# A change to a kernel

A Trainium2 kernel in raw Bass. Each change is traced through the code before it is run; then its result is given, and at the end why.

## The inputs

From the reference program:

~~~python
D_MODEL = 1024
BATCH = 1
SEQ = 512
DEPTH = 1
N_META = 16
CHUNK = 128
PAD = CHUNK - N_META
RET_HEADS = 4
RET_DK = D_MODEL // RET_HEADS
RET_DV = 2 * RET_DK
SB_HEADS = D_MODEL // 64
SB_DH = 64
D_FF = -(-8 * D_MODEL // (3 * 256)) * 256
ROPE_BASE = 10000.0
NORM_EPS = 1e-6
GN_EPS = 1e-5
PROJ_SPLIT = (
    RET_HEADS * RET_DK,
    RET_HEADS * RET_DK,
    RET_HEADS * RET_DV,
    RET_HEADS * RET_DV,
    SB_HEADS * SB_DH,
    SB_HEADS * SB_DH,
    SB_HEADS * SB_DH,
    D_MODEL,
    D_MODEL,
)
PROJ_WIDTH = sum(PROJ_SPLIT)
HEAD_DIM = 64
MIX_WIDTH = D_MODEL
W_A = MIX_WIDTH // 2
W_B = MIX_WIDTH - W_A
N_HEADS_A = W_A // HEAD_DIM
N_HEADS_B = W_B // HEAD_DIM
CONV_A_WIDTH = 3
CONV_B_WIDTH = 31
IN_PROJ_WIDTH = 3 * W_A + 2 * W_B
D_FF_2 = ((8 * D_MODEL // 3 + 255) // 256) * 256
RMS_EPS = 1e-6
LN_EPS = 1e-5
_drawn_inputs = setup_inputs
def setup_inputs(seed=0):
    out = dict(first_inputs(seed))
    for name, value in second_inputs(seed + 1).items():
        if name != "x":
            out[name + "_2"] = value
    return out
def setup_inputs(seed=0):
    import zlib
    import numpy as np
    out = dict(_drawn_inputs(seed))
    spreads = {}
    factors = {'norm_mix_post': 2.669,
     'norm_ffn_pre': 2.716,
     'norm_ffn_post': 12.965,
     'conv_b_bias_2': 43.416,
     'ln_b_gain_2': 155.24,
     'ln_b_bias_2': 200.0,
     'pre_mix_norm_2': 4.566,
     'post_mix_norm_2': 15.38,
     'pre_ffn_norm_2': 3.675,
     'post_ffn_norm_2': 17.784,
     'meta_tokens_2': 2.678}
    for name, (base, spread) in spreads.items():
        noise = np.random.default_rng([zlib.crc32(name.encode()), seed]).standard_normal(out[name].shape)
        drawn = base * np.exp(spread * noise) if base else spread * noise
        out[name] = __import__('jax').numpy.asarray(drawn.astype(out[name].dtype))
    for name, factor in factors.items():
        out[name] = (out[name] * factor).astype(out[name].dtype)
    return out
~~~

## The kernel

This version passes the check below. Parts that the changes do not touch are left out, as marked.

~~~python
from contextlib import ExitStack
import numpy as np
import concourse.bass as bass
from concourse import mybir
F32 = mybir.dt.float32
F32R = mybir.dt.float32r
ACT = mybir.ActivationFunctionType
ALU = mybir.AluOpType
P = 128
D = 1024
DT = D // P
SEQ = 512
META = 16
FULL = META + SEQ
HALF = FULL // 2
X_PITCH = 576
# ... lines 17 to 22 left out
FF_PAIRS = D_FF // 256
# ... lines 24 to 31 left out
KEY_BANK = [0, 1, 2, 2]
KEY_COL = [0, 0, 0, 256]
PARTS = [(0, 0, 512), (1, 512, 384), (2, 896, 384)]
# ... lines 35 to 46 stand in the diff
def reach():
    last, far, s = {6: 3}, {}, 0
    for phase in ("ffn0", "ffn1", "ffn", "ffn", "ffn", "ffn9"):
        for j, bank in enumerate(FF_BANKS[phase]):
            far[phase, j] = min(far.get((phase, j), 99), s - last[bank] if bank in last else 6)
            last[bank] = s
# ... lines 53 to 55 left out
def plan():
    phases = [
# ... lines 58 to 63 left out
        ("gate_b", "PP"),
        ("heads", "PPPPPPRR" * 3),
        ("head_last", "PPPPPPPP"),
# ... lines 67 to 73 stand in the diff
        ("conv_b", "PPPP"),
        ("conv_a", "PPPPPP"),
# ... lines 76 to 82 stand in the diff
    ]
    start, u, s, turn = {}, 0, 0, 0
    for name, kinds in phases:
# ... lines 86 to 99 left out
class Early:
# ... lines 101 to 108 left out
    def add(self, k):
# ... lines 110 to 146 left out
class Steps:
    def __init__(self, sem, names):
        self.sem, self.names, self.n = sem, list(names), 0
        self.index = {x: k for k, x in enumerate(self.names)}
        assert len(self.index) == len(self.names)
    def at(self, name, i=0):
        return self.index[name] + 1 + len(self.names) * i
    def step(self, name):
        want = self.names[self.n % len(self.names)]
        assert name == want, (name, want)
        self.n += 1
        return self.sem, 1
def build(nc, units, xfm, meta2, consts, dec, vecs, out):
# ... lines 160 to 162 left out
    def sem(name):
        return ctx.enter_context(nc.semaphore(name))
    X_buf = sb("X_hi", [P, DT, X_PITCH], F32R, align=256)
    X_hi = X_buf[:, :, X_PITCH - FULL:]
    XM = X_buf[:, :, 0:MROWS]
    X_lo = sb("X_lo", [P, DT, X_PITCH], F32R, align=256)[:, :, X_PITCH - FULL:]
# ... lines 169 to 173 left out
    vec = sb("vec", [P, VEC_COLS])
# ... lines 175 to 219 left out
    gate = sb("gate", [P, DT, (RQ_W + 7) // 8], F32, head)
# ... lines 221 to 240 left out
    wx_raw = sb("wx_raw", [P, 3, UNIT // 4], where=raws)
    raws.close()
    sq = sb("sq", [P, 2, FULL])
# ... lines 244 to 250 left out
    gate_in = sb("gate_in", [P, 2, SEQ], F32, ffns)
# ... lines 252 to 261 left out
    t_raw = sb("t_raw", [P, 4, DT // 2, HT], F32, t_parts)
# ... lines 263 to 265 left out
    up_in = sb("up_in", [P, 2, SEQ], F32, ffns)
    T3_raw = up_in[:, :, :].rearrange("p a (b c) -> p (a b) c", b=2)
# ... lines 268 to 281 left out
    w_loaded = [sem("w_loaded0"), sem("w_loaded1")]
# ... lines 283 to 296 left out
    sq_done = sem("sq_done")
    sq_added = sem("sq_added")
    std_ready = sem("std_ready")
# ... lines 300 to 320 left out
    qk_act = Steps(sem("qk_act"), ["K_hi0", "K_hi1", "Q_hi"])
    mk_act = Steps(sem("mk_act"), ["m_abs", "m_exp", "m_ln", "m_hi", "am_exp", "am_hi"])
    mk_dve = Steps(sem("mk_dve"), ["m_sp", "m_lo", "am_lo"])
    mk_pe = Steps(sem("mk_pe"), ["m_scores", "m_rows", "y_meta"])
# ... lines 325 to 327 left out
    v_act = Steps(sem("v_act"), ["V_hi0", "VM_hi", "V_hi1"])
    v_dve = Steps(sem("v_dve"), ["V_lo0", "VM_lo"])
    hd_act = Steps(sem("hd_act"), ["abs1", "abs2", "abs0", "exp1", "exp0", "ln1", "ln0", "hi1", "hi0", "all_hi",
                                   "a_part1", "a_part2", "a_hi1", "a_part0", "a_hi0"])
    hd_dve = Steps(sem("hd_dve"), ["sp1", "sp2", "sp0", "sp_lo1", "sp_lo0", "all1", "all2", "all3", "all_lo", "a_lo1", "a_lo0"])
    hd_pe = Steps(sem("hd_pe"), ["scores", "logs1", "logs0"])
    t_act = Steps(sem("t_act"), ["RQ_hi0", "RQ_hi1", "RK_hi0", "RK_hi1"])
    t_dve = Steps(sem("t_dve"), ["q_cos", "q_sin", "q_r1", "q_r2", "q_lo",
                                 "k_cos", "k_sin", "k_r1", "k_r2", "k_lo", "k_meta"])
    r_act = Steps(sem("r_act"), ["S_hi", "SM_hi", "V_hi0", "V_hi1", "V_hi2", "V_hi3", "VM_hi",
# ... lines 338 to 340 left out
    r_dve = Steps(sem("r_dve"), ["S0", "S1", "S2", "S3", "SM", "S_lo", "SM_lo", "VM_lo",
# ... lines 342 to 344 left out
    r_pe = Steps(sem("r_pe"), ["scores", "v_half", "v_meta", "y", "mean", "var"])
# ... lines 346 to 352 left out
    f_act = Steps(sem("f_act"), ["sig0", "sig1", "M_hi"])
    f_dve = Steps(sem("f_dve"), ["act0", "act1", "prod", "M_lo"])
    g_dve = Steps(sem("g_dve"), ["g1", "g0"])
# ... lines 356 to 362 stand in the diff
    wx_hi_ready = sem("wx_hi_ready")
    wx_lo_ready = sem("wx_lo_ready")
    eps_ready = sem("eps_ready")
    eps_added = sem("eps_added")
    acc_zero = sem("acc_zero")
    ret_zero = sem("ret_zero")
    c_act = Steps(sem("c_act"), ["y_hi0", "y_hi1", "y_hi2", "y_hi3", "zsq0", "zsq1", "zsq2", "zsq3", "ln", "std",
# ... lines 370 to 372 left out
    c_dve = Steps(sem("c_dve"), ["pad", "glu0", "glu1", "glu2", "glu3", "u0", "u1"] + short + ["ya0", "ya1", "u2", "u3"]
# ... lines 374 to 376 left out
    c_pe = Steps(sem("c_pe"), [f"{x}{t}" for x in ("mean", "var") for t in range(2)])
# ... lines 378 to 387 left out
    def index7(n, k, c):
        return 2 * (PAIRS7 * n + k - FIRST7) + c
# ... lines 390 to 393 left out
    def late_half(x):
        return x[:, 0:DT // 2, META + HT:FULL]
# ... lines 396 to 410 left out
    def as_f32(ap):
        return ap.bitcast(F32)
    def scaled(n):
        return DT * (n - (n > 2) - (n > 6))
    def g_col(name, k):
        o = VEC[name] + k
        return vec[:, o:o + 1]
    def loop(eng, n, body, peel=0):
        for i in range(peel):
            body(i)
        if peel == n:
            return
        with eng.Fori(peel, n) as i:
            body(i)
    block = ctx.enter_context(nc.Block())
    @block.sync
    def _(sync):
        for n in range(4):
            sync.dma_start(h[:, 2 * n:2 * n + 2, :].rearrange("p a b -> p (a b)"),
                           xfm[:, 2 * FULL * n:2 * FULL * (n + 1)]).then_inc(x_in[n], 16)
            if n == 0:
                sync.dma_start(vec[:, :], vecs).then_inc(vec_in, 16)
# ... lines 433 to 437 left out
        def load(u, slot, less):
# ... lines 439 to 443 left out
            sync.dma_start(w_raw[slot][:, :], units[bass.ds(u, 1), :, :].rearrange("a p c -> (a p) c"))\
                .then_inc(w_loaded[slot], 16)
# ... lines 446 to 449 left out
        def loads(first, last, less=0):
# ... lines 451 to 488 left out
    def _(pool):
        nc.gpsimd.memset(ones[:, :], 1.0).then_inc(ones_ready, 1)
        pool.wait_ge(x_lo_ready, DT)
        for r in range(2):
            other = slice(SB_DH * (1 - r), SB_DH * (2 - r))
            for n, x in enumerate((K_hi, K_lo)):
                if r or n:
                    pool.wait_ge(keys_padded, 2 * r + n)
                nc.gpsimd.memset(as_f32(x[other, :, r, :]), 0.0).then_inc(keys_padded, 1)
        for n, x in enumerate((VM_hi[MROWS:P, :, :], VM_lo[MROWS:P, :, :], m_hi[MROWS:P, :], m_lo[MROWS:P, :])):
            pool.wait_ge(keys_padded, 4 + n)
            nc.gpsimd.memset(as_f32(x), 0.0).then_inc(keys_padded, 1)
# ... lines 501 to 505 left out
        for x in (RVM_hi, RVM_lo, SM_hi, SM_lo):
            nc.gpsimd.memset(as_f32(x[:, :]), 0.0).then_inc(ret_zero, 1)
        for n in range(2):
            if n:
                for u in range(*ADDED):
                    pool.wait_ge(w_neg_ready, u - ADDED[0] + 1)
# ... lines 512 to 517 stand in the diff
                q = quarters(w_raw[slot])
                pool.wait_ge(w_loaded[slot], 16 * (at.loads(j) + 1))
                if not (type(idx) is int and idx == 0):
                    pool.wait_ge(wx_lo_ready, idx)
                nc.gpsimd.tensor_tensor(wx_raw[:, 1, :], q[:, 0, :], q[:, 2, :], ALU.add).then_inc(*wx_first.step("s3"))
                pool.wait_ge(wx_first.sem, wx_first.at("s3", idx))
# ... lines 524 to 534 stand in the diff
            at = Place("ffn9" + tag)
            first_sums(at, 0, index7(n, FF_PAIRS - 1, 0))
            first_sums(at, 1, index7(n, FF_PAIRS - 1, 1))
    @block.tensor
    def _(pe):
        def mm3(dst, w2, x2, first, last, sig=None):
            nc.tensor.matmul(dst, w2[0], x2[0], start=first, stop=False, skip_group_check=True)
            nc.tensor.matmul(dst, w2[0], x2[1], start=False, stop=False, skip_group_check=True)
            m = nc.tensor.matmul(dst, w2[1], x2[0], start=False, stop=last, skip_group_check=True)
# ... lines 544 to 552 left out
        def take(at, s, after_wide=None):
# ... lines 554 to 557 left out
        def unit(at, j, s, kind, width, x, cs=None, ready=None, after_wide=False, together=2):
            weights_ready(at, j)
            w = [ring3(r[at.ring(j)], kind) for r in (w_hi, w_lo)]
            tiles = {"P": 8, "R": 4, "E": 4, "D": 2}[kind]
# ... lines 562 to 581 left out
        def sums(n, width, ks=range(DT)):
            if n and ks[0] == 0:
                pe.wait_ge(std_ready, 2 * n - 1)
# ... lines 585 to 591 left out
        def post_sums(n, first):
            own = (DT - 2, DT - 1) if n % 2 else (DT - 1,)
            pe.wait_ge(std_ready, 2 * n - 1)
# ... lines 595 to 601 left out
        def half(n, at, j, s, kind, x, c, part):
            a, b = COLUMNS[part]
            w = [ring3(r[at.ring(j)], kind) for r in (w_hi, w_lo)]
            tiles = {"P": 8, "R": 4, "E": 4, "D": 2}[kind]
            for k in range(tiles):
                last = k == tiles - 1
                mm3(psum[:, Early(n).bank(s + c, part), 0:b - a], [y[:, k, c * P:(c + 1) * P] for y in w], x(k, a, b),
                    k == 0, last, (strip_done if part else half_done, 1) if last else None)
        def half_sums(n, part):
            e, cols = Early(n), TOKENS[part]
            dst = psum[:, e.sums(part), 0:cols.stop - cols.start]
            if part == 0:
                pe.wait_ge(std_ready, 2 * n - 1)
                pe.wait_ge(sq_added, DT * n + e.first - 1)
                pe.wait_ge(sq_half_added, e.add(DT - 3))
# ... lines 617 to 629 left out
        def first_sums():
            for k, src in ((DT - 3, normed[:, 0, :]), (DT - 1, sq[:, (DT - 1) % 2, :])):
                pe.wait_ge(*((sq_done, DT) if k == DT - 1 else (sq_added, DT - 2)))
                for hf, (a, b) in enumerate(((0, HALF), (HALF, FULL))):
                    m = nc.tensor.matmul(psum[:, 6 + hf, 0:HALF], ones[:, :], src[:, a:b], start=k < DT - 1,
                                         stop=k == DT - 1, skip_group_check=True)
                m.then_inc(sq_added, 1)
# ... lines 637 to 646 left out
        def value_strip(at, j, s, half, meta):
# ... lines 648 to 658 left out
            if half == 0:
                rows = meta.stop - meta.start
# ... lines 661 to 666 left out
        def key_strip(at, j, s, ready=None, first=False):
# ... lines 668 to 670 left out
            for k in range(DT):
                if ready:
                    pe.wait_ge(*ready(k))
                last = k == DT - 1
# ... lines 675 to 797 left out
        at = Place("quad_start")
# ... lines 799 to 810 left out
        at = Place("quad_end").four()
        pe.wait_ge(strip_free, at.strip(0))
        unit(at, 0, 0, "D", SEQ, seq_of(Y_hi, Y_lo), None, counted(y_lo_ready, 2 * QUADS - 2), False, 3)
        def gates(phase):
            at = Place(phase)
            for j in range(2):
                unit(at, j, 2 * j, "P", SEQ, from_x)
# ... lines 818 to 887 left out
        at = Place("head0")
# ... lines 889 to 908 left out
        def ffn(tag, n):
            def up_first(at):
# ... lines 911 to 914 left out
                for part, (a, b) in enumerate(COLUMNS):
                    for k in range(DT):
# ... lines 917 to 920 left out
                        last = k == DT - 1
# ... lines 922 to 930 left out
            def whole(at, j, s):
                unit(at, j, s, "P", SEQ, from_x)
            def down(at, j, s, i):
                pe.wait_ge(f_dve.sem, f_dve.at("M_lo", i))
                m = seq_of(*(x[:, :, :, :].rearrange("p a b c -> p (a b) c") for x in (M_hi, M_lo)))
                for c in range(2):
                    unit(at, j + c, s + 4 * c, "E", SEQ, m)
            def seven(at, j, s, idx, first=False):
# ... lines 939 to 941 left out
                slot = at.ring(j)
                own = [quarters(w) for w in (w_hi[slot], w_lo[slot])]
                added_to = [wx_hi[slot], wx_lo[slot]]
                early, late = slice(META, META + HT), slice(META + HT, FULL)
                r1, r3 = (psum[:, at.bank(s), HT * i:HT * (i + 1)] for i in range(2))
                r4, r2 = (psum[:, at.bank(s + i), 0:HT] for i in (1, 2))
                def product(dst, ws, q, x, first, last, sig):
                    for k in range(DT // 2):
                        mm3(dst, [w[:, q, k * P:(k + 1) * P] for w in ws], x(k), first and k == 0,
                            last and k == DT // 2 - 1, sig if k == DT // 2 - 1 else None)
                def own_x(lower, cols):
                    return lambda k: split(X_hi, X_lo, ALL, lower + k, cols)
                def sum_x(t):
                    return lambda k: split(T_hi, T_lo, ALL, t, k, ALL)
                half = DT // 2
# ... lines 957 to 967 stand in the diff
                pe.wait_ge(c7_dve.sem, c7_dve.at("u2", idx))
                product(r1, own, 1, own_x(half, early), False, True, (strip_done, 1))
                pe.wait_ge(c7_dve.sem, c7_dve.at("u3", idx))
                product(r4, own, 3, sum_x(2), False, True, (strip_done, 1))
# ... lines 972 to 978 stand in the diff
                seven(at, 5, 17, index7(n, k + 1, 1))
# ... lines 980 to 990 stand in the diff
            down(at, 4, 12, base + FF_PAIRS - 2)
            post = 4 * n + 3
            at = Place("ffn_end" + tag, depth=6)
            pe.wait_ge(f_dve.sem, f_dve.at("M_lo", base + FF_PAIRS - 1))
# ... lines 995 to 1026 left out
        at = Place("conv_b")
# ... lines 1028 to 1032 left out
        pe.wait_ge(std_ready, 2 * 3 + 2)
# ... lines 1034 to 1047 left out
        at = Place("conv_a")
# ... lines 1049 to 1051 left out
        at = Place("w_out2_a").eight()
# ... lines 1053 to 1067 left out
        at = Place("w_out2_b").eight()
# ... lines 1069 to 1081 left out
    def _(act):
        def a(out_, in_, f, **kw):
            return nc.scalar.activation(out_, in_, f, **kw)
        def split_hi(at, j):
            act.wait_ge(w_loaded[at.ring(j)], 16 * (at.loads(j) + 1))
            u = at.unit(j)
            if type(u) is int and added(u + 2):
                a(w_lo[at.ring(j)][:, :], w_raw[at.ring(j)][:, :], ACT.Copy, scale=-1.0).then_inc(w_neg_ready, 1)
            a(place_of(at.unit(j) + 2, at.ring(j))[0], w_raw[at.ring(j)][:, :], ACT.Copy).then_inc(w_hi_ready, 1)
        def strips(at, s, n=1):
            act.wait_ge(strip_done, at.strip(s) + n)
# ... lines 1093 to 1232 left out
        at = Place("quad_start")
# ... lines 1234 to 1250 left out
        at = Place("quad_end")
        strips(at, 7)
        split_hi(at, 0)
        def gates(phase):
            use("sigmoid")
            act.wait_ge(strip_free, START[phase][1])
            at = Place(phase)
            for m in range(DT):
                if m >= 2:
                    act.wait_ge(gate_used, m - 1)
                if m < 4:
                    a(sig[:, m % 2, 0:SEQ], logit[:, m, :], ACT.Sigmoid).then_inc(logit_gate, 1)
                    continue
                strips(at, m - 4)
                a(sig[:, m % 2, 0:SEQ], strip_view(at.bank(m - 4), SEQ), ACT.Sigmoid).then_inc(strip_free, 1)
                if m % 2:
                    split_hi(at, m // 2 - 2)
# ... lines 1268 to 1334 left out
        at = Place("head0")
# ... lines 1336 to 1343 left out
        at = Place("head_out")
        for k in range(DT):
            act.wait_ge(mixed, k + 1)
            a(X_hi[:, k, META:FULL], acc[:, k, :], ACT.Copy).then_inc(m_split_hi, 1)
# ... lines 1348 to 1354 left out
        def half_square(n, k, part, at):
# ... lines 1356 to 1360 left out
            if part == 0 and k - 2 >= e.first:
                act.wait_ge(sq_half_added, e.add(k - 2))
# ... lines 1363 to 1383 left out
        at = Place("w_out")
# ... lines 1385 to 1402 left out
        def pre_ffn(n, gain, at):
# ... lines 1404 to 1407 left out
        def ffn(tag, n):
            def sigmoids(at, s, i):
                for c in range(2):
                    act.wait_ge(strip_free, at.strip(s + c) + 1)
                    a(silu_a[:, c, :], gate_in[:, c, :], ACT.Sigmoid).then_inc(*f_act.step(f"sig{c}"))
            def hidden(i, dst):
                act.wait_ge(f_dve.sem, f_dve.at("prod", i))
                a(dst, silu_a[:, :, :], ACT.Copy).then_inc(*f_act.step("M_hi"))
            def slot(n):
                return M_hi[:, n % 2, :, :]
            def sums_hi(at, j, idx):
                act.wait_ge(wx_second.sem, wx_second.at("s4", idx))
                a(wx_hi[at.ring(j)][:, :, :], wx_raw[:, :, :], ACT.Copy).then_inc(wx_hi_ready, 1)
            def wholes(at):
# ... lines 1422 to 1445 stand in the diff
                a(dst[:, 0, 0:HT], r1, ACT.Copy).then_inc(*c7_act.step("a"))
                if between:
                    between()
                strips(at, s)
                act.wait_ge(c7_dve.sem, c7_dve.at("u2", idx))
                a(dst[:, 0, 0:HT], r1, ACT.Copy).then_inc(strip_free, 1)
            def gate(at, s, k, between):
                act.wait_ge(f_dve.sem, f_dve.at("act1", base + k - 1))
                takes(at, s, index7(n, k, 0), gate_in, between)
            def gated(k):
# ... lines 1456 to 1461 stand in the diff
                split_hi(at, -1)
                gate(at, 0, k, lambda: hidden(base + k - 1, slot(up_next)))
                strips(at, 2)
                sums_hi(at, 0, index7(n, k + 1, 0))
                split_hi(at, 0)
                takes(at, 3, index7(n, k, 1), up_in, lambda: gated(k))
# ... lines 1468 to 1470 left out
                else:
                    sums_hi(at, 1, index7(n, k + 1, 1))
                    split_hi(at, 1)
                gate(at, 6, k + 1, lambda: hidden(base + k, slot(up_next + 1)))
                strips(at, 8)
# ... lines 1476 to 1489 stand in the diff
                strips(at, 11)
                split_hi(at, 3)
                hidden(base + k + 1, last_hidden(wx_hi, at.ring(0)))
# ... lines 1493 to 1497 left out
            base = FF_PAIRS * n
            use("sigmoid")
# ... lines 1500 to 1506 stand in the diff
            use("ln, exp")
            for k in range(2):
# ... lines 1509 to 1518 left out
        at = Place("ffn_end")
# ... lines 1520 to 1537 left out
        def conv_hi(k, part):
            cols = slice(HALF, FULL) if part else slice(0, HALF)
            act.wait_ge(*((norm_scaled, scaled(4) + k + 1) if part else (scaled_pre, k + 1)))
            a(X_hi[:, k, cols], normed[:, k % 2, cols], ACT.Copy).then_inc(x_hi_ready if part else x_hi_pre, 1)
# ... lines 1542 to 1561 left out
        at = Place("conv_b")
        def take(at, s, n, f, dst, free=None):
# ... lines 1564 to 1578 left out
        at = Place("conv_a")
        for half in range(2):
# ... lines 1581 to 1588 left out
        at = Place("w_out2_a").eight()
# ... lines 1590 to 1601 left out
        a(std[:, 0:SEQ], psum[:, VAR_BANK, :], ACT.Ln, scale=1.0 / WB, bias=g_col("ln_eps", 0)).then_inc(*c_act.step("ln"))
# ... lines 1603 to 1619 left out
        at = Place("w_out2_b")
# ... lines 1621 to 1648 left out
    def _(dve):
        v = nc.vector
        def split_lo(at, j):
            dve.wait_ge(w_hi_ready, at.unit(j) + 3)
            hi, lo = place_of(at.unit(j) + 2, at.ring(j))
            v.tensor_tensor(lo, w_raw[at.ring(j)][:, :], as_f32(hi), ALU.subtract).then_inc(w_lo_ready, 1)
        def strips(at, s, n=1):
            dve.wait_ge(strip_done, at.strip(s) + n)
# ... lines 1657 to 1665 left out
        def stt(out_, in0, scalar, in1, op0, op1):
            return v.scalar_tensor_tensor(out=out_, in0=in0, scalar=scalar, in1=in1, op0=op0, op1=op1)
# ... lines 1668 to 1682 left out
        def norm_add(n, p, gain, then=None):
# ... lines 1684 to 1717 left out
        def half_strip(n, at, k, part, copy=False):
# ... lines 1719 to 1724 left out
            ins = v.tensor_copy(dst, src) if copy else v.tensor_tensor(dst, dst, src, ALU.add)
# ... lines 1726 to 1730 left out
        def add_halves(n, gain, part, then, ks=range(DT)):
# ... lines 1732 to 1830 left out
        def key_lo(t, at, s, p):
            for r in range(2):
                own = slice(SB_DH * r, SB_DH * (r + 1))
                dve.wait_ge(qk_act.sem, qk_act.at(f"K_hi{r}", p))
                ins = v.tensor_tensor(wide(K_lo[own, t, r, :]), strip_view(at.bank(s), FULL)[own],
# ... lines 1836 to 1852 left out
        def value_lo(at, half, i):
            dve.wait_ge(v_act.sem, v_act.at(f"V_hi{half}", i))
            blocks = (slice(None), slice(4 * half, 4 * half + 4), slice(0, 3, 2), slice(None))
            ins = v.tensor_tensor(V_lo[blocks],
# ... lines 1857 to 1871 left out
        def add_up(dst, at, s, ms, norm=None):
# ... lines 1873 to 1939 left out
        at = Place("quad_start")
# ... lines 1941 to 1952 left out
        at = Place("quad_end").four()
# ... lines 1954 to 1957 left out
        def gates(phase, use_gate):
            at = Place(phase)
            for m in range(DT):
                if m < 4:
                    dve.wait_ge(logit_gate, m + 1)
                else:
                    dve.wait_ge(strip_free, at.strip(m - 4) + 1)
                use_gate(m, sig[:, m % 2, 0:SEQ])
                if m in (5, 7):
                    split_lo(at, m // 2 - 2)
# ... lines 1968 to 2000 left out
        def head_body(at, i, has_next):
# ... lines 2002 to 2042 left out
            for e in range(1, 4):
# ... lines 2044 to 2046 left out
                v.tensor_tensor(squares[0], squares[0], squares[e], ALU.add).then_inc(*r_dve.step(f"sqs{e}"))
# ... lines 2048 to 2075 left out
            else:
                for n in range(3):
# ... lines 2078 to 2082 left out
                    for m in ms:
                        dve.wait_ge(gate_used, DT + m + 1)
                        v.tensor_tensor(acc[:, m, :], acc[:, m, :], ret[:, m, :], ALU.add).then_inc(premixed, 1)
                    split_lo(at, 5 + n)
        at = Place("head0")
# ... lines 2088 to 2102 left out
        at = Place("head_out").four()
# ... lines 2104 to 2107 left out
        for m in range(DT):
# ... lines 2109 to 2115 left out
            v.tensor_tensor(acc[:, m, :], acc[:, m, :], ret[:, m, :], ALU.add).then_inc(mixed, 1)
# ... lines 2117 to 2136 left out
        def ffn(tag, n):
            def gates_in(at, s):
                for c in range(2):
                    strips(at, s + c)
                    v.tensor_tensor(gate_in[:, c, :], strip_view(at.bank(s + c), SEQ), std[:, 0:SEQ], ALU.mult)\
                        .then_inc(strip_free, 1)
            def gates(i):
                for c in range(2):
                    dve.wait_ge(f_act.sem, f_act.at(f"sig{c}", i))
                    v.tensor_tensor(silu_a[:, c, :], silu_a[:, c, :], gate_in[:, c, :], ALU.mult)\
                        .then_inc(*f_dve.step(f"act{c}"))
            def ups(at, s, i):
                for c in range(2):
                    strips(at, s + c)
                    dve.wait_ge(f_dve.sem, f_dve.at(f"act{c}", i))
                    v.tensor_tensor(silu_a[:, c, :], silu_a[:, c, :], strip_view(at.bank(s + c), SEQ), ALU.mult)\
                        .then_inc(strip_free, 1)
                dve.wait_ge(strip_free, at.strip(s + 1) + 1)
                v.tensor_copy(silu_a[:, 0, 0:1], silu_a[:, 0, 0:1]).then_inc(*f_dve.step("prod"))
            def hidden_lo(i, hi, lo):
                dve.wait_ge(f_act.sem, f_act.at("M_hi", i))
                v.tensor_tensor(lo, silu_a[:, :, :], as_f32(hi), ALU.subtract).then_inc(*f_dve.step("M_lo"))
            def slot(n):
                return M_hi[:, n % 2, :, :], M_lo[:, n % 2, :, :]
            def sums_of(at, j, idx):
                q = quarters(w_raw[at.ring(j)])
                dve.wait_ge(wx_first.sem, wx_first.at("s1", idx))
                v.tensor_tensor(wx_raw[:, 0, :], q[:, 0, :], q[:, 2, :], ALU.add).then_inc(*wx_second.step("s2"))
                dve.wait_ge(wx_second.sem, wx_second.at("s2", idx))
                v.tensor_tensor(wx_raw[:, 2, :], q[:, 1, :], wx_raw[:, 0, :], ALU.add).then_inc(*wx_second.step("s4"))
            def sums_lo(at, j, idx):
                dve.wait_ge(wx_hi_ready, idx + 1)
                v.tensor_tensor(wx_lo[at.ring(j)][:, :, :], wx_raw[:, :, :], as_f32(wx_hi[at.ring(j)][:, :, :]), ALU.subtract)\
# ... lines 2170 to 2227 stand in the diff
                    .then_inc(*c7_dve.step("u2"))
                dve.wait_ge(c7_pe.sem, c7_pe.at("P7", idx))
                dve.wait_ge(c7_dve.sem, c7_dve.at("u2", idx))
                v.tensor_tensor(dst[:, 1, HT:SEQ], dst[:, 0, HT:SEQ], psum[:, at.bank(s + 1), 0:HT], ALU.add)\
                    .then_inc(*c7_dve.step("u3"))
            def corner22(at, s, idx, dst):
                dve.wait_ge(c7_pe.sem, c7_pe.at("P5", idx))
                dve.wait_ge(c7_dve.sem, c7_dve.at("u3", idx))
                stt(dst[:, 1, HT:SEQ], psum[:, at.bank(s + 2), 0:HT], -1.0, dst[:, 1, HT:SEQ], ALU.mult, ALU.subtract)\
                    .then_inc(*c7_dve.step("c22"))
# ... lines 2238 to 2247 left out
            def deviate(at, s, k, c):
                dve.wait_ge(strip_free, at.strip(s + 2 - c) + 1)
                if c:
                    dve.wait_ge(c7_dve.sem, c7_dve.at("c22", index7(n, k, 0)))
                v.tensor_tensor(gate_in[:, c, :], gate_in[:, c, :], std[:, 0:SEQ], ALU.mult)\
                    .then_inc(*g_dve.step(f"g{c}"))
            def gated(k):
                for c in (1, 0):
                    dve.wait_ge(f_act.sem, f_act.at(f"sig{1 - c}", base + k))
                    v.tensor_tensor(silu_a[:, c, :], silu_a[:, c, :], gate_in[:, c, :], ALU.mult)\
                        .then_inc(*f_dve.step(f"act{1 - c}"))
            def gate_corners(at, s, k):
                corner21(at, s, gate_in)
                deviate(at, s, k, 1)
                corner12(at, s, gate_in)
                deviate(at, s, k, 0)
            def prod(at, s, k):
                corner21(at, s, up_in)
                corner12(at, s, up_in)
                dve.wait_ge(strip_free, at.strip(s + 2) + 1)
                dve.wait_ge(c7_dve.sem, c7_dve.at("c22", index7(n, k, 1)))
                dve.wait_ge(f_dve.sem, f_dve.at("act1", base + k))
                v.tensor_tensor(silu_a[:, :, :], silu_a[:, :, :], up_in[:, :, :], ALU.mult)\
                    .then_inc(*f_dve.step("prod"))
            def pair_and_gate(at, k, up_next, down_next):
# ... lines 2273 to 2283 left out
                corner22(at, 3, u, up_in)
                gated(k)
                if not down_next:
                    sums_of(at, 1, index7(n, k + 1, 1))
                prod(at, 3, k)
                if not down_next:
                    sums_lo(at, 1, index7(n, k + 1, 1))
                chain(at, 6, g2, gate_in)
                split_lo(at, 1)
# ... lines 2293 to 2317 stand in the diff
                chain(at, 9, u2, up_in)
                split_lo(at, 2)
                corner22(at, 9, u2, up_in)
                gated(k + 1)
                prod(at, 9, k + 1)
                split_lo(at, 3)
                hidden_lo(base + k + 1, *(last_hidden(x, at.ring(0)) for x in (wx_hi, wx_lo)))
                add_down(at, 12, range(4))
                split_lo(at, 4)
                add_down(at, 12, range(4, DT))
                if not n:
                    split_lo(at, 5)
            base = FF_PAIRS * n
            at = Place("ffn0" + tag, depth=6)
            dve.wait_ge(std_ready, 2 * (4 * n + 2) + 2)
# ... lines 2333 to 2341 stand in the diff
            add_up(acc, at, 0, range(2), post)
            for k in range(2, DT):
                half_strip(post, at, k, 0)
# ... lines 2345 to 2354 left out
        def conv_split(part, ks):
# ... lines 2356 to 2358 left out
            dve.wait_ge(*((std_ready, 10) if part else (std_pre, 2)))
            for k in range(ks.start, ks.stop + 1):
# ... lines 2361 to 2365 left out
                if k > ks.start:
                    dve.wait_ge(hi, earlier + k)
                    v.tensor_tensor(X_lo[:, k - 1, cols], normed[:, (k - 1) % 2, cols], as_f32(X_hi[:, k - 1, cols]),
                                    ALU.subtract).then_inc(lo, 1)
# ... lines 2370 to 2383 left out
        def taps(n):
            for _ in range(n):
# ... lines 2386 to 2389 left out
                if k == 0:
                    ins = v.tensor_scalar(z[:, t, :], shifted, w, g_col("conv_b_bias", t), ALU.mult, ALU.add)
                else:
                    dve.wait_ge(conv_step, TAP_ORDER.index((t, k - 1)) + 1)
                    ins = stt(z[:, t, :], shifted, w, z[:, t, :], ALU.mult, ALU.add)
                ins.then_inc(conv_step, 1)
# ... lines 2396 to 2405 left out
        def short_conv(half):
# ... lines 2407 to 2411 left out
            for k in range(TAPS_A):
                for c in range(2):
# ... lines 2414 to 2417 left out
                    if k == 0:
                        ins = v.tensor_scalar(c_in[:, c, 0:SEQ], shifted, w, None, ALU.mult)
                    else:
                        ins = stt(c_in[:, c, 0:SEQ], shifted, w, c_in[:, c, 0:SEQ], ALU.mult, ALU.add)
                    ins.then_inc(*c_dve.step(name))
# ... lines 2423 to 2461 left out
        for t in range(CT):
            stt(z[:, t, :], psum[:, MEAN_BANK, :], -1.0 / WB, z[:, t, :], ALU.mult, ALU.add).then_inc(*c_dve.step(f"zc{t}"))
# ... lines 2464 to 2481 left out
        at = Place("w_out2_b").eight()
# ... lines 2483 to 2508 left out
VEC, VEC_COLS = {}, 0
# ... lines 2510 to 2513 left out
    VEC[_name] = VEC_COLS
# ... lines 2515 to 2519 left out
    half = RET_DK // 2
# ... lines 2521 to 2543 left out
def lay_out(inp):
# ... lines 2545 to 2555 left out
    rq, rk, rv, rg, sq, sk, sv, ga, gb = np.cumsum([0, 1024, 1024, 2048, 2048, 1024, 1024, 1024, 1024])
# ... lines 2557 to 2574 left out
    def ffn(g, go, u, uo, d):
        r = []
        for k in range(FF_PAIRS):
            of = P_unit if k < FIRST7 else Q_unit
            r.append(of(g, go + 256 * k))
            last = k == FF_PAIRS - 1
# ... lines 2581 to 2604 left out
    rows = np.arange(P)[:, None]
# ... lines 2606 to 2629 left out
~~~

## The check

Each version is built for the chip and then run in the instruction-level simulator with its race detector on. The run must end, and the outputs must be finite and agree with the reference within bounds. A version can fail by a data race, a semaphore race, a deadlock, NaN or inf, wrong values, a read of memory that it has not written, or a refusal by the build. The simulator fills memory that was never written with NaN and refuses most reads of bytes that still belong to an earlier tile.

## Change 1, to the kernel above

~~~diff
--- before.py
+++ after.py
@@ -35,12 +35,12 @@
 BLOCKED = -(2.0 ** 100)
 RQ_W = 4 * (SEQ + FULL + 2 * META)
 STRIPS = {"P": 2, "R": 4, "E": 4, "D": 8, "S": 3}
-FIRST7 = 3
+FIRST7 = 2
 PAIRS7 = FF_PAIRS - FIRST7
 HT = SEQ // 2
 FF_BANKS = {
     "ffn0": (4, 5, 0, 1),
-    "ffn1": (2, 3, 6, 4, 5, 0, 1, 2, 3, 6, 4, 5, 0, 3, 1, 2),
+    "ffn1": (2, 3, 6, 4, 5, 0, 1, 2, 3, 6, 4, 5, 0, 1, 3, 2, 6, 0),
     "ffn": tuple((j + 3) % 7 for j in range(20)),
     "ffn9": tuple((j + 3) % 7 for j in range(20)),
 }
@@ -67,7 +67,7 @@
         ("head_out", "RR"),
         ("w_out", "P" * 4),
         ("ffn0", "PP"),
-        ("ffn1", "PPPEEP"),
+        ("ffn1", "PPSEES"),
         ("ffn", "SSSEES" * 3),
         ("ffn9", "SSSSEE"),
         ("ffn_end", "D"),
@@ -76,7 +76,7 @@
         ("w_out2_a", "RR"),
         ("w_out2_b", "RR"),
         ("ffn0_2", "PP"),
-        ("ffn1_2", "PPPEEP"),
+        ("ffn1_2", "PPSEES"),
         ("ffn_2", "SSSEES" * 3),
         ("ffn9_2", "SSSSEE"),
         ("ffn_end_2", "D"),
@@ -356,7 +356,8 @@
     c7_pe = Steps(sem("c7_pe"), ["P6", "P7", "P5"])
     c7_act = Steps(sem("c7_act"), ["a"])
     c7_dve = Steps(sem("c7_dve"), ["u2", "u3", "c22"])
-    t_sums = Steps(sem("t_sums"), ["b12", "t1", "t2", "t4", "t3", "t1_lo", "t2_lo", "t4_lo", "t3_lo"])
+    t_sums = Steps(sem("t_sums"), ["b12", "b11", "t1", "b22", "t3", "t2", "b21", "t4"])
+    t_low = Steps(sem("t_low"), ["t1_lo", "t2_lo", "t4_lo", "t3_lo"])
     t_high = Steps(sem("t_high"), ["t1_hi", "t2_hi", "t4_hi", "t3_hi"])
     wx_first = Steps(sem("wx_first"), ["s3", "s1"])
     wx_second = Steps(sem("wx_second"), ["s2", "s4"])
@@ -512,6 +513,26 @@
                     pool.dma_start(as_f32(w_lo[u % 2][:, :]), w_raw[u % 2][:, :], accum_op=ALU.add)\
                         .then_inc(w_lo_added[u % 2], 16)
             pool.wait_ge(post_done, (2 * n + 1) * DT)
+            gain = VEC["pre_ffn" + ("2" if n else "")]
+            half = DT // 2
+            def quarter(name, dst, below, late):
+                rows = slice(half * below, half * (below + 1))
+                of_rows = vec[:, gain + half * below:gain + half * (below + 1)].unsqueeze(2).broadcast_to([P, half, HT])
+                nc.gpsimd.tensor_tensor(dst, h[:, rows, META + HT * late:META + HT * (late + 1)], of_rows, ALU.mult)\
+                    .then_inc(*t_sums.step(name))
+                pool.wait_ge(t_sums.sem, t_sums.at(name, n))
+            def joined(name, dst, a, b, op):
+                nc.gpsimd.tensor_tensor(dst, a, b, op).then_inc(*t_sums.step(name))
+                pool.wait_ge(t_sums.sem, t_sums.at(name, n))
+            b12, t1, t2, t4 = (t_raw[:, x, :, :] for x in range(4))
+            quarter("b12", b12, 0, 1)
+            quarter("b11", t1, 0, 0)
+            joined("t1", t1, t1, b12, ALU.subtract)
+            quarter("b22", t2, 1, 1)
+            joined("t3", T3_raw, t2, b12, ALU.subtract)
+            joined("t2", t2, t2, t1, ALU.add)
+            quarter("b21", t4, 1, 0)
+            joined("t4", t4, t4, t2, ALU.subtract)
             nc.gpsimd.memset(acc[:, :, :], 0.0).then_inc(acc_zero, 1)
             def first_sums(at, j, idx):
                 slot = at.ring(j)
@@ -524,11 +545,11 @@
                 nc.gpsimd.tensor_tensor(q[:, 2, :], q[:, 2, :], q[:, 3, :], ALU.add).then_inc(*wx_first.step("s1"))
             tag = "_2" if n else ""
             at = Place("ffn1" + tag)
-            first_sums(at, 4, index7(n, FIRST7, 0))
-            first_sums(at, 5, index7(n, FIRST7, 1))
+            for j, (k, c) in ((0, (2, 0)), (3, (2, 1)), (4, (3, 0)), (5, (3, 1))):
+                first_sums(at, j, index7(n, k, c))
             def period(i):
                 at = Place("ffn" + tag, i, 6, 20, 2)
-                k = FIRST7 + 2 * i
+                k = 3 + 2 * i
                 for j, (kk, c) in ((0, (1, 0)), (3, (1, 1)), (4, (2, 0)), (5, (2, 1))):
                     first_sums(at, j, index7(n, k + kk, c))
             loop(pool, 3, period)
@@ -957,11 +978,11 @@
                 taken(0)
                 product(r1, own, 0, own_x(0, early), True, False, None)
                 if first:
-                    pe.wait_ge(t_sums.sem, t_sums.at("t4_lo", n))
+                    pe.wait_ge(t_low.sem, t_low.at("t4_lo", n))
                 product(r3, added_to, 0, sum_x(1), False, True, c7_pe.step("P6"))
                 taken(1)
                 if first:
-                    pe.wait_ge(t_sums.sem, t_sums.at("t3_lo", n))
+                    pe.wait_ge(t_low.sem, t_low.at("t3_lo", n))
                 product(r4, added_to, 1, own_x(0, late), True, False, c7_pe.step("P7"))
                 taken(2)
                 product(r2, own, 2, sum_x(0), True, False, c7_pe.step("P5"))
@@ -972,7 +993,7 @@
                 pe.wait_ge(c7_dve.sem, c7_dve.at("c22", idx))
                 product(r2, added_to, 2, own_x(half, late), False, True, (strip_done, 1))
             def period(at, k):
-                seven(at, 0, 0, index7(n, k, 0), True)
+                seven(at, 0, 0, index7(n, k, 0))
                 seven(at, 1, 3, index7(n, k, 1))
                 seven(at, 2, 6, index7(n, k + 1, 0))
                 down(at, 3, 9, base + k)
@@ -980,11 +1001,12 @@
             base = FF_PAIRS * n
             up_first(Place("ffn0" + tag, depth=6))
             at = Place("ffn1" + tag, depth=7)
-            for j in range(3):
+            for j in range(2):
                 whole(at, j, 2 * j)
-            down(at, 3, 6, base + 1)
-            whole(at, 5, 14)
-            loop(pe, 3, lambda i: period(Place("ffn" + tag, i, 6, 20, 7), FIRST7 + 2 * i))
+            seven(at, 2, 4, index7(n, 2, 0), True)
+            down(at, 3, 7, base + 1)
+            seven(at, 5, 15, index7(n, 2, 1))
+            loop(pe, 3, lambda i: period(Place("ffn" + tag, i, 6, 20, 7), 3 + 2 * i))
             at = Place("ffn9" + tag, depth=7)
             for j in range(4):
                 seven(at, j, 3 * j, index7(n, FF_PAIRS - 2 + j // 2, j % 2))
@@ -1422,24 +1444,18 @@
                 for t, (name, scale) in enumerate((("t1", 1.0), ("t2", -1.0), ("t4", -1.0))):
                     act.wait_ge(t_sums.sem, t_sums.at(name, n))
                     a(T_hi[:, t, :, :], t_raw[:, t + 1, :, :], ACT.Copy, scale=scale).then_inc(*t_high.step(f"{name}_hi"))
-                    if t == 1:
-                        strips(at, 1)
-                        split_hi(at, 0)
                 sigmoids(at, 0, base + 1)
+                strips(at, 1)
+                sums_hi(at, 0, index7(n, 2, 0))
+                split_hi(at, 0)
                 strips(at, 3)
-                split_hi(at, 1)
-                hidden(base + 1, slot(1))
-                strips(at, 5)
-                split_hi(at, 2)
-                sigmoids(at, 4, base + 2)
-                strips(at, 9)
-                split_hi(at, 3)
-                strips(at, 13)
-                sums_hi(at, 4, index7(n, FIRST7, 0))
-                split_hi(at, 4)
-                strips(at, 15)
                 act.wait_ge(t_sums.sem, t_sums.at("t3", n))
                 a(late_half(X_hi), T3_raw, ACT.Copy).then_inc(*t_high.step("t3_hi"))
+                split_hi(at, 1)
+                gate(at, 4, 2, lambda: hidden(base + 1, slot(1)))
+                strips(at, 6)
+                split_hi(at, 2)
+                downs(at, 2, -2)
             def takes(at, s, idx, dst, between=None):
                 r1 = psum[:, at.bank(s), 0:HT]
                 act.wait_ge(c7_pe.sem, c7_pe.at("P6", idx))
@@ -1456,6 +1472,15 @@
                 for c in (1, 0):
                     act.wait_ge(g_dve.sem, g_dve.at(f"g{c}", PAIRS7 * n + k - FIRST7))
                     a(silu_a[:, c, :], gate_in[:, c, :], ACT.Sigmoid).then_inc(*f_act.step(f"sig{1 - c}"))
+            def downs(at, k, s):
+                gated(k)
+                strips(at, s + 12)
+                sums_hi(at, 3, index7(n, k, 1))
+                split_hi(at, 3)
+                strips(at, s + 16)
+                sums_hi(at, 4, index7(n, k + 1, 0))
+                split_hi(at, 4)
+                takes(at, s + 17, index7(n, k, 1), up_in)
             def pair_and_gate(at, k, up_next, down_next):
                 strips(at, -1)
                 sums_hi(at, -1, index7(n, k, 1))
@@ -1476,14 +1501,7 @@
                 split_hi(at, 2)
             def period(at, k):
                 pair_and_gate(at, k, 0, True)
-                gated(k + 1)
-                strips(at, 12)
-                sums_hi(at, 3, index7(n, k + 1, 1))
-                split_hi(at, 3)
-                strips(at, 16)
-                sums_hi(at, 4, index7(n, k + 2, 0))
-                split_hi(at, 4)
-                takes(at, 17, index7(n, k + 1, 1), up_in)
+                downs(at, k + 1, 0)
             def final(at, k):
                 pair_and_gate(at, k, 0, False)
                 takes(at, 9, index7(n, k + 1, 1), up_in, lambda: gated(k + 1))
@@ -1500,7 +1518,7 @@
             sigmoids(Place("ffn0" + tag, depth=6), 0, base)
             hidden(base, slot(0))
             wholes(Place("ffn1" + tag, depth=7))
-            loop(act, 3, lambda i: period(Place("ffn" + tag, i, 6, 20, 7), FIRST7 + 2 * i))
+            loop(act, 3, lambda i: period(Place("ffn" + tag, i, 6, 20, 7), 3 + 2 * i))
             final(Place("ffn9" + tag, depth=7), FF_PAIRS - 2)
             at = Place("ffn_end" + tag, depth=6)
             post = 4 * n + 3
@@ -2170,58 +2188,29 @@
                     .then_inc(wx_lo_ready, 1)
             def add_down(at, s, ms):
                 add_up(acc, at, s + ms[0], ms)
-            gain = "pre_ffn" + ("2" if n else "")
-            half = DT // 2
-            def x_part(k, late):
-                return h[:, k, META + HT * late:META + HT * (late + 1)]
-            def token_sums(which):
-                for k in range(half):
-                    last = (lambda ins, name: ins.then_inc(*t_sums.step(name)) if k == half - 1 else ins)
-                    if which == "b12":
-                        last(v.tensor_scalar(t_raw[:, 0, k, :], x_part(k, 1), g_col(gain, k), None, ALU.mult), which)
-                    elif which == "t1":
-                        last(stt(t_raw[:, 1, k, :], x_part(k, 0), g_col(gain, k), t_raw[:, 0, k, :], ALU.mult, ALU.subtract), which)
-                    elif which == "t2":
-                        last(stt(t_raw[:, 2, k, :], x_part(half + k, 1), g_col(gain, half + k), t_raw[:, 1, k, :],
-                                 ALU.mult, ALU.add), which)
-                    elif which == "t4":
-                        last(stt(t_raw[:, 3, k, :], x_part(half + k, 0), g_col(gain, half + k), t_raw[:, 2, k, :],
-                                 ALU.mult, ALU.subtract), which)
-                    else:
-                        last(stt(T3_raw[:, k, :], x_part(half + k, 1), g_col(gain, half + k), t_raw[:, 0, k, :],
-                                 ALU.mult, ALU.subtract), which)
-                dve.wait_ge(t_sums.sem, t_sums.at(which, n))
             def token_lo(t, name, scale):
                 dve.wait_ge(t_high.sem, t_high.at(f"{name}_hi", n))
                 stt(T_lo[:, t, :, :], t_raw[:, t + 1, :, :], scale, as_f32(T_hi[:, t, :, :]), ALU.mult, ALU.subtract)\
-                    .then_inc(*t_sums.step(f"{name}_lo"))
+                    .then_inc(*t_low.step(f"{name}_lo"))
             def wholes(at):
                 hidden_lo(base, *slot(0))
-                for which in ("b12", "t1", "t2", "t4"):
-                    token_sums(which)
-                gates_in(at, 0)
-                split_lo(at, 0)
-                gates(base + 1)
-                token_sums("t3")
                 for t, (name, scale) in enumerate((("t1", 1.0), ("t2", -1.0), ("t4", -1.0))):
                     token_lo(t, name, scale)
+                gates_in(at, 0)
+                sums_of(at, 0, index7(n, 2, 0))
+                gates(base + 1)
+                sums_lo(at, 0, index7(n, 2, 0))
+                split_lo(at, 0)
+                dve.wait_ge(t_high.sem, t_high.at("t3_hi", n))
+                v.tensor_tensor(late_half(X_lo), T3_raw, as_f32(late_half(X_hi)), ALU.subtract).then_inc(*t_low.step("t3_lo"))
                 ups(at, 2, base + 1)
+                chain(at, 4, index7(n, 2, 0), gate_in)
                 split_lo(at, 1)
+                corner22(at, 4, index7(n, 2, 0), gate_in)
                 hidden_lo(base + 1, *slot(1))
-                gates_in(at, 4)
-                split_lo(at, 2)
-                gates(base + 2)
-                add_down(at, 6, range(4))
-                split_lo(at, 3)
-                add_down(at, 6, range(4, 6))
-                sums_of(at, 4, index7(n, FIRST7, 0))
-                add_down(at, 6, range(6, DT))
-                sums_lo(at, 4, index7(n, FIRST7, 0))
-                split_lo(at, 4)
-                sums_of(at, 5, index7(n, FIRST7, 1))
-                ups(at, 14, base + 2)
-                dve.wait_ge(t_high.sem, t_high.at("t3_hi", n))
-                v.tensor_tensor(late_half(X_lo), T3_raw, as_f32(late_half(X_hi)), ALU.subtract).then_inc(*t_sums.step("t3_lo"))
+                gate_corners(at, 4, 2)
+                dve.wait_ge(acc_zero, n + 1)
+                downs(at, 2, -2)
             def chain(at, s, idx, dst):
                 dve.wait_ge(c7_act.sem, c7_act.at("a", idx))
                 v.tensor_tensor(dst[:, 0, HT:SEQ], dst[:, 0, 0:HT], psum[:, at.bank(s), HT:SEQ], ALU.add)\
@@ -2293,25 +2282,27 @@
                 corner22(at, 6, g2, gate_in)
                 hidden_lo(base + k, *slot(up_next + 1))
                 gate_corners(at, 6, k + 1)
+            def downs(at, k, s):
+                u, g = index7(n, k, 1), index7(n, k + 1, 0)
+                split_lo(at, 2)
+                gated(k)
+                add_down(at, s + 9, range(2))
+                sums_of(at, 3, u)
+                add_down(at, s + 9, range(2, 4))
+                sums_lo(at, 3, u)
+                split_lo(at, 3)
+                add_down(at, s + 9, range(4, 6))
+                sums_of(at, 4, g)
+                add_down(at, s + 9, range(6, DT))
+                sums_lo(at, 4, g)
+                chain(at, s + 17, u, up_in)
+                split_lo(at, 4)
+                corner22(at, s + 17, u, up_in)
+                sums_of(at, 5, index7(n, k + 1, 1))
+                prod(at, s + 17, k)
             def period(at, k):
-                u2, g3 = index7(n, k + 1, 1), index7(n, k + 2, 0)
                 pair_and_gate(at, k, 0, True)
-                split_lo(at, 2)
-                gated(k + 1)
-                add_down(at, 9, range(2))
-                sums_of(at, 3, u2)
-                add_down(at, 9, range(2, 4))
-                sums_lo(at, 3, u2)
-                split_lo(at, 3)
-                add_down(at, 9, range(4, 6))
-                sums_of(at, 4, g3)
-                add_down(at, 9, range(6, DT))
-                sums_lo(at, 4, g3)
-                chain(at, 17, u2, up_in)
-                split_lo(at, 4)
-                corner22(at, 17, u2, up_in)
-                sums_of(at, 5, index7(n, k + 2, 1))
-                prod(at, 17, k + 1)
+                downs(at, k + 1, 0)
             def final(at, k):
                 u2 = index7(n, k + 1, 1)
                 pair_and_gate(at, k, 0, False)
@@ -2333,9 +2324,8 @@
             gates_in(at, 0)
             gates(base)
             ups(at, 2, base)
-            dve.wait_ge(acc_zero, n + 1)
             wholes(Place("ffn1" + tag, depth=7))
-            loop(dve, 3, lambda i: period(Place("ffn" + tag, i, 6, 20, 7), FIRST7 + 2 * i))
+            loop(dve, 3, lambda i: period(Place("ffn" + tag, i, 6, 20, 7), 3 + 2 * i))
             final(Place("ffn9" + tag, depth=7), FF_PAIRS - 2)
             at = Place("ffn_end" + tag, depth=6)
             post = 4 * n + 3
~~~

### Trace

1. The diff, in order.
   - `FIRST7` 3→2. `PAIRS7` becomes 11−2 = 9, since D_FF = 2816 gives `FF_PAIRS` = 11.
   - `FF_BANKS["ffn1"]` goes from 16 to 18 banks, and both ffn1 phases become "PPSEES".
   - `t_sums` gets eight Pool steps, and a new semaphore `t_low` takes the four DVE ones.
   - Pool computes the token sums into `t_raw` and `T3_raw` (alias of `up_in`) from `h` and `vec`, before `acc` is zeroed.
   - Pool gets four `first_sums` calls in ffn1.
   - PE: pair 2 runs as two `seven` products, and `first=True` moves to the first one.
   - ACT: `wholes` rewritten, `downs` split off.
   - DVE: `token_sums` removed, `wholes` and `downs` changed, the `acc_zero` wait moved.

2. Do the strips match the plan? P,P,S,E,E,S gives 0-1, 2-3, 4-6, 7-10, 11-14, 15-17, so 18 strips. PE uses `2 * j` for j=0,1, then 4, `down` at 7, and 15. With s=−2, `downs` waits for strips 10 and 14, adds from 7 and takes 15. In the period (s=0) these are 12, 16, 9 and 17, the old numbers.

3. Are banks reused too early? Strips 0-6 have banks 2,3,6,4,5,0,1. Strips 7-13 repeat 2,3,6,4,5,0,1. Strip 14 has bank 3 (last strip 8), 15 has 2 (7), 16 has 6 (9), 17 has 0 (12). Period strip 0 has bank 3, last used by strip 14. `reach()` computes these distances (strip 17: 5, period strip 0: 4). Strip 12 is freed by `add_down`, before `chain(at, s + 17, ...)`, and that add waits for nothing in strips 15-17. Strips 4, 5 and 6 take banks 5, 0 and 1 from ffn0 strips 1, 2 and 3, distance 7. The body of `take` is left out.

4. Indices. `index7(0,2,0)` = 0. Pool ffn1: (2,0),(2,1),(3,0),(3,1) = 0..3 at j = 0,3,4,5, that is units 2, 5, 6, 7. Period i=0, k=3: 4..7. Middle i=1: 8..11. Last i=2, k=7: 12..15. ffn9: 16, 17. n=1 starts at 18. ACT `sums_hi`: 0,1,2 in ffn1, then 3 at j=−1, 4, 5, 6, and so on to 17. DVE makes the same sequence, its ffn1 idx 3 coming from `sums_of(at, 5, ...)`. `g_dve` for k=2 is index 0. No step is skipped.

5. Does the Pool arithmetic match the removed code? Old: t1 = b11−b12, t2 = b22+t1, t4 = b21−t2, t3 = b22−b12. New: `joined("t1", t1, t1, b12, subtract)`; t3 from raw b22 before t2 overwrites it; t2 += t1; t4 = b21−t2. Same. Issue order b12,b11,t1,b22,t3,t2,b21,t4 equals the `Steps` list, as its assertion requires. Each op is followed by a wait at its own step, so reads of earlier results are closed even though the Trainium skill (GPSIMD Engine Reference) says consecutive Pool instructions are no barrier between cores.

6. Operand legality: all SBUF, F32, on Pool. `h[:, rows, ...]` is [128,4,256], `vec` broadcast is [128,4,256] with step 0, `t_raw[:, x]` is [128,4,256], `T3_raw` is [128,4,256] from [128,2,512]. No PSUM operand appears. `VEC["pre_ffn"...]` is the key that `g_col` used.

7. Are `t_raw` and `up_in` free when Pool writes? The write waits `post_done` at (2n+1)·8 = 8, then 24. For n=1 the readers of n=0 (ACT copies, DVE `token_lo`, `prod`) precede the DVE work that raises post_done. What shares bytes with the `ffns`, `t_parts` and `raws` allocations stands in left-out lines, so earlier writes against other tenants cannot be settled. `wx_raw` too is now written earlier, once unit 2 is loaded.

8. RAW on the sums: ACT waits `t_sums.at(name, n)` before each T_hi copy and `at("t3", n)` before `T3_raw`. DVE follows through `t_high`. PE waits `t_low` "t4_lo" before `sum_x(1)` and "t3_lo" before `own_x(0, late)`. `t_low` issue order t1,t2,t4,t3 matches.

9. Is X's lower late half overwritten while PE still needs b12? Its last readers are wholes j=0,1, ending at strip 3. ACT does `strips(at, 3)` before the t3 copy; DVE waits `t3_hi` before X_lo. In `seven` the late lower half is meant to be T3, and it waits for t3_lo.

10. `up_in` as T3_raw against its use as a destination: `takes(at, s + 17, ..., up_in)` waits P6 of idx 1. PE gives that after seven idx 0, which waited for t3_lo. Closed.

11. `gate_in`: `gate(at, 4, 2, ...)` waits `act1` of base+1, after both DVE products read it. `silu_a`: sigmoids of pair 2 wait g1/g0, issued after DVE `hidden_lo(base + 1, ...)`; ACT's own copy comes in `between`.

12. Cycle check in ffn1. DVE `gates_in(at,0)` needs strips 0,1. ACT sigmoids follow. DVE `sums_lo` needs `wx_hi_ready` 1, which ACT gives after strip 1 and s4; s4 comes from DVE `sums_of`, already issued. DVE then waits t3_hi; ACT needs only strip 3, whose PE unit needs neither. DVE `ups` gives prod before `chain`; ACT gives "a" before `between`, which waits prod. `chain` u2 unlocks both PE's r1 and ACT's second copy. Then P5, c22, M_lo, and PE may do `down`. In `downs`, Pool idx 1 waits `wx_lo_ready` 1 (done) and idx 2 waits 2, given by `sums_lo(at,3,u)` before `sums_of(at,4,g)`. No loop.

13. Weight buffers. Units 2, 3, 4, 5 and 6 are split after strips 1, 3, 6, 10 and 14, each the end of the former owner of that ring slot. The wx slot of idx 2 was last read by seven idx 0, done by strip 14. Pool's in-place `q[:, 2, :]` sum precedes `split_hi` through s4.

14. Removed waits. The `acc_zero` wait now stands before ffn1's `downs`, whose `add_down` is the first printed use of `acc` after zeroing. The extra memset delay cannot loop, since nothing that Pool waits for first, `post_done` included, needs that `downs`. The h reads by Pool precede the next h write through t4 → ACT → DVE.

15. Semaphore order: strip 4 is freed by ACT only after u2, which follows DVE's frees of 2 and 3. Strip 15 needs u2 of idx 1, after all adds of 7-14. No foreign increment meets those waits.

16. Weighing: no printed line yields a fault. The riskiest accesses are Pool's early writes of `T3_raw` and `wx_raw`. The first is closed toward its visible users by `pool.wait_ge(post_done, (2 * n + 1) * DT)` and the t3_lo wait, with unseen allocation overlap as the remaining doubt. A data race there would be the first failure. The forecast is a pass.

Verdict before the run: it passes the check (chance of passing: 73 in 100).

### Result

The version failed with a data race.

~~~text
RaceCondition: Single-core race (core 0)
WRITE(wx_raw) without proper synchronization with prior op READ(sq) which is PE instruction #5081, but this WRITE is only synchronized with PE instructions through #4911.
Prior Instruction I-4790 :  PE Matmult wait:S[sq_done]>=24 out=[dt.float32@psum_set+3072:[[4096, 128], [1, 512]]] in=[dt.float32@sq_set+528:[[1056, 128], [1, 512]], dt.float32@ones_set:[[128, 128], [1, 128]]] start_tensor_calc=False stop_tensor_calc=True tile_size=(128, 128) tile_position=(0, 0)  update:S[sq_added]++1
Current Instruction I-481 :  PL TensorTensor wait:S[w_loaded0]>=528 out=[dt.float32@wx_raw_set+512:[[1536, 128], [1, 512]]] in=[dt.float32@w_raw0_set:[[2048, 128], [1, 512]], dt.float32@w_raw0_set+1024:[[2048, 128], [1, 512]]] op=AluOpType.add  update:S[wx_first]++1
~~~

## Trying a fix

Pool's TensorTensor is the `s3` sum: it writes `wx_raw[:, 1, :]`, columns 512 to 1023. `raws.close()` precedes the allocation of `sq`, and the message places `sq[:, 1, :]`, from column 528, on the same bytes. The PE Matmult waits `sq_done` 24 = 3·`DT`, so it is likely the last square sum of norm 2, the pre-FFN norm. Pool waited only for `post_done` 8, one norm earlier, and for `w_loaded0` 528 = 16·33. Neither follows that Matmult. `first_sums(at, j, ...)` starting at j=0 instead of 4 exposed this. Step 7 noticed the earlier write but left the overlap open. Pool must wait for the norm's completion: `std_ready` at `2 * (4 * n + 2) + 2`, DVE's own wait. Placed after the `acc` memset, it covers both passes and leaves the token sums early.

~~~diff
--- before.py
+++ after.py
@@ -535,4 +535,5 @@
             joined("t4", t4, t4, t2, ALU.subtract)
             nc.gpsimd.memset(acc[:, :, :], 0.0).then_inc(acc_zero, 1)
+            pool.wait_ge(std_ready, 2 * (4 * n + 2) + 2)
             def first_sums(at, j, idx):
                 slot = at.ring(j)
~~~

The standard deviation of norm `4n+2` needs every square sum, so `std_ready` 6 and 14 should order Pool after PE's reads of `sq` and ACT's writes. DVE already waits for these counts in ffn0, before any printed consumer of `wx_first`, so no cycle appears. Pool adds no increment. The remaining risk is a second overlap in left-out allocations, mainly under `t_raw` or `up_in` in the second pass, or a count that the first race hid. Chance of passing: 74 in 100.

The patched version passed the check.

The run confirms that the added `std_ready` wait closes the reported race and that no second fault shows; the patched version was not run on a chip. It cures the fault, giving up overlap of Pool's `wx_first` sums with the norm. "Pool waited only for `post_done` 8" and `w_loaded0` is too narrow: `pool.wait_ge(x_lo_ready, DT)` and the `t_sums` waits also precede, harmlessly. A wait at the top of `first_sums` is another place. The lines that raise `std_ready` are left out: that its counts 6 and 14 follow the norm's last square sum is inferred from DVE's own wait, and the passing run agrees.

## Why change 1 failed

The deciding rule comes from the Trainium skill (Trainium Architecture — The Big Picture): engines synchronise only through semaphores, and unsynchronised access to one memory is a real hazard. A chip could therefore form a wrong norm if the add lands first (not run). In the passing kernel the first call was j=4. Its raw slot is refilled with unit 6 only after the split of unit 4, which ACT did after `strips(at, 5)`; that chain is the likely protection.

The trace in hindsight. Step 7 went wrong. It saw that "`wx_raw` too is now written earlier, once unit 2 is loaded", but declared the sharing unsettled because of left-out lines. The deciding lines are printed: the allocation of `wx_raw` with `where=raws`, `raws.close()`, then the allocation of `sq`. A region closed and followed at once by another allocation points to reused bytes.

Listing Pool's waits for index 0 would then have shown none that follows the pre-FFN sums, while DVE's printed wait in ffn0, `dve.wait_ge(std_ready, 2 * (4 * n + 2) + 2)`, names the event that Pool lacked.

Step 14 checked the moved `acc_zero` wait, but no step asked which implicit wait went away when the first call moved from unit 6 to unit 2. Step 16 named `wx_raw` among the riskiest writes, closed only `T3_raw`, and still forecast a pass. The bank and index counts in steps 2 to 4 hold on recount.

To carry over. When a change moves the first write of a scratch buffer earlier, find which buffers share its region, as after a `close()`, and check that the write is ordered after their last earlier reads and writes, since a weight-load wait that came late may have ordered it by accident.
